# A change to a kernel

A Trainium2 kernel in Tile. Each change is traced through the code before it is run; then its result is given, and at the end why.

## The inputs

From the reference program:

~~~python
D_MODEL = 1024
BATCH = 1
SEQ = 256
DEPTH = 2
MOBA_HEADS = 8
MOBA_HEAD_DIM = 64
MOBA_BLOCK = 256
MOBA_TOPK = 3
MOBA_Q_CHUNK = 32
RET_HEADS = 4
RET_DK = 64
RET_DV = 128
RET_CHUNK = 256
SSD_D_INNER = 512
SSD_HEAD_DIM = 64
SSD_HEADS = SSD_D_INNER // SSD_HEAD_DIM
SSD_GROUPS = 2
SSD_STATE = 128
SSD_CONV = 4
SSD_CHUNK = 256
SSD_XBC = SSD_D_INNER + 2 * SSD_GROUPS * SSD_STATE
SB_HEADS = 8
SB_HEAD_DIM = 64
SB_Q_BLOCK = 128
MOBA_W = MOBA_HEADS * MOBA_HEAD_DIM
RET_W = RET_HEADS * RET_DV
SB_W = SB_HEADS * SB_HEAD_DIM
N_BRANCH = 4
BRANCH_W = 512
IN_SIZES = (MOBA_W, MOBA_W, MOBA_W,
            RET_HEADS * RET_DK, RET_HEADS * RET_DK, RET_W, RET_W,
            SSD_D_INNER, SSD_XBC, SSD_HEADS,
            SB_W, SB_W, SB_W,
            N_BRANCH * D_MODEL)
IN_WIDTH = int(sum(IN_SIZES))
SPLIT_POINTS = tuple(int(p) for p in np.cumsum(IN_SIZES)[:-1])
D_FF = 2816
N_EXPERTS = 8
TOP_K = 2
D_FF_EXPERT = 3584
N_DENSE = (DEPTH + 1) // 2
LN_EPS = 1e-5
~~~

The reference program's inputs, by name, type and shape:

~~~text
x: float32 [1, 256, 1024]
c: float32 [1, 1024]
w_ada: float32 [2, 1024, 6144]
b_ada: float32 [2, 6144]
w_in: float32 [2, 1024, 10248]
conv_w: float32 [2, 4, 1024]
conv_b: float32 [2, 1024]
dt_bias: float32 [2, 8]
a_log: float32 [2, 8]
d_skip: float32 [2, 8]
ssm_norm_g: float32 [2, 512]
ret_gn_g: float32 [2, 512]
ret_gn_b: float32 [2, 512]
w_br: float32 [2, 4, 512, 1024]
w_out: float32 [2, 1024, 1024]
ln1_g: float32 [2, 1024]
ln1_b: float32 [2, 1024]
ln2_g: float32 [2, 1024]
ln2_b: float32 [2, 1024]
ffn_w_gu: float32 [1, 1024, 5632]
ffn_w_down: float32 [1, 2816, 1024]
router_w: float32 [1, 1024, 8]
router_b: float32 [1, 8]
expert_w_gu: float32 [1, 8, 1024, 7168]
expert_w_down: float32 [1, 8, 3584, 1024]
~~~

## The kernel

This version passes the check below. Parts that the changes do not touch are left out, as marked.

~~~python
from contextlib import ExitStack
import numpy as np
import concourse.bass as bass
import concourse.tile as tile
from concourse import mybir
from concourse._compat import with_exitstack
F32 = mybir.dt.float32
F32R = mybir.dt.float32r
I32 = mybir.dt.int32
U32 = mybir.dt.uint32
AF = mybir.ActivationFunctionType
ALU = mybir.AluOpType
AX = mybir.AxisListType
PSUM = bass.MemoryType.PSUM
P = 128
D = 1024
DEPTH = 2
NE = 8
FF = 2816
FE = 3584
ALPHA = (2.0 * DEPTH) ** 0.25
LN_EPS = 1e-5
NORM_EPS = 1e-6
NEG = -1e30
CAP = 128
OFF = dict(mq=0, mk=512, mv=1024, rq=1536, rk=1792, rv=2048, rg=2560, sz=3072, xbc=3584,
# ... lines 27 to 32 stand in the diff
    WIN_T[_n] = [(_i + 2 * j, _i + 2 * j + 1) for j in range(_c)]
    _i += 2 * _c
for _n, _c in N_ORDER:
    WIN_N[_n] = [(_i + 2 * j, _i + 2 * j + 1) for j in range(_c)]
    _i += 2 * _c
NWIN = _i
C_ID, C_M3, C_NT, C_AL, C_IO, C_NEG, C_DEC, C_END = np.cumsum(
    [0, 128, 384, 128, 384, 257, 1, 1536]).tolist()
S_C, S_CW, S_CB, S_DS, S_NG, S_GG, S_GB, S_L1G, S_L1B, S_L2G, S_L2B, S_DTB, S_AL, S_SDT, S_BA, S_END = np.cumsum(
    [0, 8, 32, 8, 4, 4, 4, 4, 8, 8, 8, 8, 8, 8, 64, 48]).tolist()
def shape_constants():
    p = np.arange(P)[:, None]
    f = np.arange(P)[None, :]
    c = np.zeros((P, C_END), np.float64)
# ... lines 47 to 52 left out
    c[:, C_AL:C_AL + 128] = np.where(f <= p, f - p, NEG)
    c[:, C_AL + 128:C_AL + 256] = f - p - 128
    c[:, C_AL + 256:C_AL + 384] = np.where(f <= p, f - p, NEG)
    for h in range(4):
        lg = np.log(1.0 - 2.0 ** (-5.0 - h))
        o = C_DEC + 384 * h
        c[:, o:o + 128] = np.where(f >= p, np.exp(np.maximum(f - p, 0) * lg), 0.0)
        c[:, o + 128:o + 256] = np.exp((f + 128 - p) * lg)
        c[:, o + 256:o + 384] = c[:, o:o + 128]
    c[:, C_IO:C_IO + 257] = np.arange(257)[None, :]
    return c.astype(np.float32)
def pack(inp):
    a = {k: np.asarray(v) for k, v in inp.items()}
    cont = np.ascontiguousarray
    o = {}
    o["x"] = cont(a["x"][0])
    o["xT"] = cont(a["x"][0].T.reshape(8, P, 256).transpose(1, 0, 2))
    wa = a["w_ada"].reshape(DEPTH, D, 2, 3, 8, P)[:, :, :, 0:2]
    o["adaT"] = cont(wa.transpose(0, 2, 4, 5, 3, 1).reshape(DEPTH, 2, 8, P, 2048))
    wa = a["w_ada"].reshape(DEPTH, 4, 2, P, 2, 3, D)[:, :, :, :, :, 2]
    o["adaR"] = cont(wa.transpose(0, 4, 1, 3, 2, 5).reshape(DEPTH, 2, 4, P, 2048))
    o["c"] = cont(a["c"])
    o["bada"] = cont(a["b_ada"])
    def ttile(w):
        return w.reshape(-1, 4, P, w.shape[1] // 512, 4, P).transpose(3, 0, 2, 4, 1, 5).reshape(-1, P, 2048)
    def ntile(w, kk):
        k, n = w.shape
        kh = k // P // kk
        return w.reshape(kh, kk, P, n // 512, 512).transpose(3, 0, 2, 1, 4).reshape(-1, P, 2048)
    win = []
    for l in range(DEPTH):
        w = a["w_in"][l]
        parts = [ttile(w[:, OFF[n]:OFF[n] + 512 * c]) for n, c in T_ORDER]
# ... lines 86 to 91 stand in the diff
    o["fgu"] = cont(gu.transpose(4, 0, 2, 5, 3, 1, 6).reshape(FF // P, P, 2048))
    dn = a["ffn_w_down"][0].reshape(FF // 256, 2, P, 2, 512).transpose(3, 0, 2, 1, 4).reshape(FF // 256, 2, P, 1024)
    o["fdn"] = cont(dn.transpose(0, 2, 1, 3).reshape(FF // 256, P, 2048))
    eg = a["expert_w_gu"][0].reshape(NE, 2, 4, P, 2, FE // 512, 512)
    o["egu"] = cont(eg.transpose(0, 5, 4, 1, 3, 2, 6).reshape(NE, FE // 512, 2, 2, P, 2048))
    o["edn"] = cont(a["expert_w_down"][0].reshape(NE, FE // 256, 2, P, D).transpose(0, 1, 3, 2, 4)
                    .reshape(NE, FE // 256, P, 2048))
    def col(v):
        return v.reshape(-1, P).T
    sm = np.zeros((DEPTH, P, S_END), np.float32)
    for l in range(DEPTH):
        s = sm[l]
        s[:, S_C:S_C + 8] = col(a["c"][0])
        s[:, S_CW:S_CW + 32] = a["conv_w"][l].reshape(4, 8, P).transpose(2, 1, 0).reshape(P, 32)
        s[:, S_CB:S_CB + 8] = col(a["conv_b"][l])
        s[:, S_DS:S_DS + 4] = col(np.repeat(a["d_skip"][l], 64))
# ... lines 108 to 116 left out
        s[:, S_SDT:S_SDT + 64] = a["w_in"][l][:, OFF["sdt"]:OFF["sdt"] + 8].reshape(8, P, 8).transpose(1, 0, 2).reshape(P, 64)
        s[:, S_BA:S_BA + 48] = col(a["b_ada"][l])
    o["sm"] = sm
    rt = np.zeros((P, 72), np.float32)
    rt[:, :64] = a["router_w"][0].reshape(8, P, NE).transpose(1, 0, 2).reshape(P, 64)
    rt[:, 64:] = a["router_b"][0][None, :]
    o["rt"] = rt
    o["lnp"] = cont(np.stack([np.stack([a[n][l] for n in ("ln1_g", "ln1_b", "ln2_g", "ln2_b")]) for l in range(DEPTH)]))
    o["cst"] = shape_constants()
    return o
@with_exitstack
def trunk(ctx: ExitStack, tc: tile.TileContext, I, out, dbg=None):
# ... lines 129 to 131 left out
    cp = ctx.enter_context(tc.tile_pool(name="cp", bufs=1))
    xp = ctx.enter_context(tc.tile_pool(name="xp", bufs=1))
    hp = ctx.enter_context(tc.tile_pool(name="hp", bufs=1))
    rowp = ctx.enter_context(tc.tile_pool(name="rowp", bufs=1))
    st = ctx.enter_context(tc.tile_pool(name="st", bufs=1))
    pm = ctx.enter_context(tc.tile_pool(name="pm", bufs=4, space=PSUM))
    px = ctx.enter_context(tc.tile_pool(name="px", bufs=4, space=PSUM))
    def tap(name, t):
        if dbg is not None and name in dbg:
# ... lines 141 to 143 left out
    def xbank():
        return px.tile([P, 512], F32, name="mx")
    order = []
    def add(aps):
        order.extend((ap, None) for ap in aps)
    def ada_T(l, part):
        return [(I["adaT"][l, part, j], ada_cols(l, part, j)) for j in range(8)]
    def ada_R(l, part):
        return [(I["adaR"][l, part, i], ada_row(l, part, i)) for i in range(4)]
    def weave(start, at, every, chunks):
        for k, c in enumerate(chunks):
            order.insert(start + at + k * (every + 1), c)
    def add_mixer(l):
# ... lines 157 to 169 stand in the diff
            if nm in WIN_T:
                if not (l == 0 and nm in ("bq", "bk")):
                    add(win[i] for q in WIN_T[nm] for i in q)
            else:
                add(win[i] for i in WIN_N[nm][0])
        for i, n in enumerate(BRANCHES):
            gs = [[win[j] for j in WIN_T["gates"][2 * n + c]] for c in range(2)]
            ys = [[I["wbr"][l, n, c]] for c in range(2)]
# ... lines 178 to 186 stand in the diff
        add(I["fdn"][f] for f in range(FF // 256))
        weave(start, *WFF, ada_T(1, 0) + ada_R(1, 0))
        add_mixer(1)
        state["experts"] = len(order)
        add_experts()
        hls.extend(i for i, o in enumerate(order) if o[1] is None)
    def add_experts():
        prev = None
        for e in range(NE):
            for f in range(FE // 512):
                add(I["egu"][e, f, gu, kh] for gu in range(2) for kh in range(2))
                if prev is not None:
                    add(prev)
                prev = [I["edn"][e, 2 * f + i] for i in range(2)]
        add(prev)
    raws, again, parts, hls, aside = {}, {}, {}, [], {}
    state = dict(dma=0, half=0, done=0, mix=0, st2=None, raw=0, ring=0)
    RAW, RAW2, HALVES, AHEAD = 3, 5, 5, 3
    def emit_dma(n=1):
        for _ in range(n):
            i = state["dma"]
            if i == len(order):
                return
            for t, ap in aside.pop(i, ()):
                nc.sync.dma_start(t, ap)
            if state["st2"] is not None and state["ring"] % (RAW + RAW2) < RAW2:
# ... lines 213 to 219 stand in the diff
                nc.sync.dma_start(raw, order[i][0])
            raws[i] = raw
            state["dma"] += 1
            state["ring"] += 1
            if hasattr(order[i][1], "prep"):
                order[i][1].prep()
    def emit_into(alloc, last=0):
        i, pieces = state["dma"], alloc()
        n = 2048 // len(pieces)
        for j, t in enumerate(pieces):
            nc.sync.dma_start(t, order[i][0][:, j * n:(j + 1) * n])
# ... lines 231 to 233 left out
    def pop_raw(i):
        raws.pop(i)
        again.pop(i, emit_dma)()
    def raw_upto(i):
        while state["raw"] < i:
            n = state["raw"]
            if order[n][1] is not None:
                order[n][1](raws[n])
                pop_raw(n)
            state["raw"] += 1
    def split_upto(q):
        while state["half"] <= min(q, 2 * len(hls) - 1):
            q0 = state["half"]
            i, h = hls[q0 // 2], q0 % 2
            raw_upto(i)
            hi = st.tile([P, 1024], F32R, name="whi", bufs=HALVES)
            lo = st.tile([P, 1024], F32R, name="wlo", bufs=HALVES)
            if isinstance(raws[i], tuple):
                m = len(raws[i]) // 2
                src = raws[i][h * m:(h + 1) * m]
            else:
                n = 512 if q0 in (0, 2 * len(hls) - 1) else 1024
                src = [raws[i][:, c:c + n] for c in range(h * 1024, (h + 1) * 1024, n)]
            n = 1024 // len(src)
            for j, raw in enumerate(src):
                c = slice(j * n, (j + 1) * n)
                act.activation(hi[:, c], raw, AF.Copy)
# ... lines 261 to 267 stand in the diff
            state["half"] += 1
    evacs = []
    tasks = []
    def flush():
        for e in evacs[:]:
            i = evacs.index(e)
            if callable(e):
                e = evacs[i] = e()
            if not hasattr(e, "send") or next(e, "end") == "end":
                evacs.pop(i)
    def flush_all():
        while evacs:
            flush()
    def step():
        if tasks:
            try:
                next(tasks[0])
            except StopIteration:
                tasks.pop(0)
    def drain():
        while tasks:
            step()
    def half(fs):
        q = state["done"]
        split_upto(q)
        flush()
        split_upto(q + AHEAD)
        for f in fs(*parts.pop(q)):
            f()
        state["done"] += 1
        step()
        if q - state["mix"] in EXTRA[state["mix"] > 0]:
            step()
    def by_token(fs, end):
# ... lines 302 to 310 left out
        for i, h in ((0, 1), (0, 2), (1, 1), (1, 2), (2, 1), (3, 1), (2, 2), (3, 2)):
            for f in fs(h, i, *parts[q + i]):
                f()
            if h == 2:
                parts.pop(q + i)
# ... lines 316 to 321 left out
    def part_banks():
        return [ps[:, 0:n1 - n0] for ps, (t, n0, n1) in zip((bank(), bank(), xbank()), PART)]
    def mm3(ps, a, b, start, stop, **kw):
        def f():
            pe.matmul(ps, a[0], b[0], start=start, stop=False, **kw)
            pe.matmul(ps, a[0], b[1], start=False, stop=False, **kw)
            pe.matmul(ps, a[1], b[0], start=False, stop=stop, **kw)
        return f
    def sub(pair, *idx):
        return tuple(t[idx] for t in pair)
    def split(hi, lo, src):
        act.activation(hi, src, AF.Copy)
        dve.tensor_sub(lo, src, hi.bitcast(F32))
# ... lines 335 to 341 stand in the diff
    x = [xp.tile([P, D], F32, name=f"x{t}") for t in range(2)]
    xT = I["xT"].rearrange("p k t -> p (k t)")
    one = cp.tile([P, 1], F32, name="one")
    pool.memset(one, 1.0)
    nhalf = cp.tile([P, 16], F32, name="nhalf")
    pool.memset(nhalf, -0.5)
    ident = cst[:, C_ID:C_ID + 128]
    pick = cp.tile([40, 8], F32R, name="pick")
    mask3 = cst[:, C_M3:C_M3 + 384]
    U = cst[:, C_M3:C_M3 + 128]
    ONE = one.to_broadcast([P, P])
    NT = cst[:, C_NT:C_NT + 128]
# ... lines 354 to 364 stand in the diff
    A0, B0 = (cp.tile([P, 8], F32, name=n) for n in ("A0", "B0"))
    def ada_cols(l, part, j):
        def f(raw):
            if j == 0:
                modT[l, part] = cp.tile([P, 2, 8], F32, name=f"mod{l}{part}")
            m = modT[l, part]
            for i in range(2):
                r = raw[:, i * D:(i + 1) * D]
                dve.scalar_tensor_tensor(r, r, 1.0, crow, op0=ALU.mult, op1=ALU.mult, accum_out=m[:, i, j:j + 1])
            bias = sm[l][:, S_BA + 24 * part:S_BA + 24 * part + 16].rearrange("p (i j) -> p i j", i=2)
# ... lines 375 to 398 stand in the diff
                step()
            acc = modrow["acc"] = rowp.tile([P, D], F32, name="acc", bufs=1)
            pool.memset(acc, 0.0)
            o = (3 * part + 2) * D
            nc.gpsimd.dma_start(acc[0:1, :], I["bada"][l:l + 1, o:o + D])
        def f(raw):
            acc = modrow["acc"]
            for k in range(2):
                dve.scalar_tensor_tensor(acc, raw[:, k * D:(k + 1) * D], cact[:, 2 * i + k:2 * i + k + 1], acc,
                                         op0=ALU.mult, op1=ALU.add)
            if i == 3:
                modrow.pop("acc")
# ... lines 411 to 418 left out
    def row_end(l, part, acc):
        t = rowp.tile([P, D], F32, name="grow", bufs=2)
        pbs = [xbank() for _ in range(2)]
        for i, pb in enumerate(pbs):
# ... lines 423 to 425 left out
        for i, pb in enumerate(pbs):
# ... lines 427 to 439 left out
    def ln_part(ps, grow, t, n0, n1):
        cs = slice(n0, n1)
# ... lines 442 to 445 left out
    def ln_first(pss, grow):
        for t in range(2):
            ln_part(pss[t], grow, t, 0, 512)
# ... lines 449 to 455 left out
    def ln_fin(t, mv=None):
        mv = mv or ln_stat(t)
        for c in range(2):
            cs = slice(c * 512, (c + 1) * 512)
            dve.tensor_scalar(x[t][:, cs], x[t][:, cs], mv[:, 0:1], mv[:, 3:4], op0=ALU.subtract, op1=ALU.mult)
    def ln_last(pss, grow, AB):
        def end(part):
            ln_part(pss[part], grow, *PART[part])
            if part != 1:
                ln_fin(PART[part][0])
            if part == 2:
                hT = state["hT"] = new_hT()
                modulate(hT, 0, transposes(0), *AB)
                row = state.pop("row")
                next(row)
                modulate(hT, 1, transposes(1), *AB)
                next(row)
        return end
    def transposes(t):
        pts = []
        for kh in range(2):
            pts.append(xbank())
# ... lines 478 to 481 left out
    def modulate(hT, t, pts, A, B):
        for kh in range(2):
            h32 = rowp.tile([P, 4, 128], F32, name="h32", bufs=2)
            for j in range(4):
                k = 4 * kh + j
                act.activation(h32[:, j], pts[kh][:, j * 128:(j + 1) * 128], AF.Identity, scale=A[:, k:k + 1],
                               bias=B[:, k:k + 1])
            h = sub(hT, A_, slice(4 * kh, 4 * kh + 4), slice(t * 128, t * 128 + 128))
            if t:
                dve.tensor_copy(h[0], h32)
            else:
                act.activation(h[0], h32, AF.Copy)
            dve.tensor_sub(h[1], h32, h[0].bitcast(F32))
    def lnrow(l, i, pool_):
        t = pool_.tile([P, D], F32, name="lnrow", bufs=2)
        nc.gpsimd.dma_start(t, I["lnp"][l, i:i + 1, :].to_broadcast([P, D]))
        return t
    def load_rows():
        nc.gpsimd.dma_start(cst[0:8, C_NT:C_NT + 512], I["lnp"][1].rearrange("i (c n) -> (i c) n", c=2))
    def row_half(ps, i, c):
        r = 2 * i + c
        pe.matmul(ps, ident[0:8, r:r + 1].to_broadcast([8, P]), cst[0:8, C_NT:C_NT + 512], start=True, stop=True)
# ... lines 504 to 508 left out
    def units_N(a, nchunk, evac):
        pss = [bank() for _ in range(2)]
        for i in range(nchunk):
            for h in range(2):
                k0 = 4 * i + 2 * h
                half(lambda hi, lo: [mm3(pss[t], sub(a, A_, k0 + k, slice(t * 128, t * 128 + 128)),
                                         sub((hi, lo), A_, slice(k * 512, (k + 1) * 512)),
                                         k0 + k == 0, k0 + k == 4 * nchunk - 1)
                                     for t in range(2) for k in range(2)])
        evacs.append(lambda: evac(pss))
    def mixer(l, hT, mp):
        s = sm[l]
        def a4(dt=F32):
            return mp.tile([P, 1024], dt, name="a4", bufs=9)
        def w3():
            return mp.tile([P, 384], F32, name="w3", bufs=6)
        def part_T(pss, kh, k1, rhs, evac=None):
            for h in range(2):
                half(lambda hi, lo: [mm3(pss[h][:, f * 256:(f + 1) * 256],
                                         sub((hi, lo), A_, slice((4 * f + k) * 128, (4 * f + k + 1) * 128)),
                                         sub(rhs, A_, 4 * kh + k), kh == 0 and k == 0 and f == 0,
                                         4 * kh + k == k1, skip_group_check=True)
                                     for f in range(2) for k in range(4)])
                if evac is not None:
                    evacs.append(lambda h=h: evac(pss[h], h))
        def unit_T(evac, pss=None):
# ... lines 535 to 541 stand in the diff
            t = a4()
            scale = 0.125 if name in ("bq", "mq", "rq") else 1.0
            def ev(ps, h):
                o = t[:, h * 512:(h + 1) * 512]
                if name in ("sz", "rg"):
                    act.activation(o, ps, AF.Silu)
                elif scale == 1.0 or (name == "rq" and h == 1):
                    dve.tensor_copy(o, ps)
                else:
                    act.activation(o, ps, AF.Copy, scale=scale)
                if h == 1:
                    ready.add(name)
            unit_T(ev, pss)
            return t.rearrange("p (f t) -> p f t", t=256)
        def proj_N(name):
            t = a4()
            def ev(pss):
                act.activation(t[:, 0:512], pss[0], AF.Copy)
                dve.tensor_copy(t[:, 512:1024], pss[1])
                ready.add(name)
            units_N(hT, 2, ev)
# ... lines 563 to 565 left out
        def values(o, p, v, ws):
            for j in range(2):
                pe.matmul(o[64 * j:64 * j + 64, :], v[:, 0, 128 * p + 64 * j:128 * p + 64 * j + 64], ws[j][:, 0:256],
                          start=True, stop=False, skip_group_check=True)
            for j in range(2):
                pe.matmul(o[64 * j:64 * j + 64, 128:256], v[:, 1, 128 * p + 64 * j:128 * p + 64 * j + 64],
                          ws[j][:, 256:384], start=False, stop=True, skip_group_check=True)
# ... lines 573 to 580 left out
        T = {}
        ready = set()
        state["mix"] = state["done"]
        def need(*names):
            while not all(n in ready for n in names):
                yield
        def conv_evac(j):
            def ev(ps, h):
# ... lines 589 to 605 left out
                act.activation(acc, acc, AF.Silu)
                if j == 1 and h == 1:
                    ready.add("xbc")
            return ev
        def ssd_task():
            yield from need("xbc")
# ... lines 612 to 620 left out
            ps = xbank()
            for k in range(8):
                mm3(ps[0:8, 0:256], sub(wdt, A_, slice(k * 8, k * 8 + 8)), sub(hT, A_, k), k == 0, k == 7)()
            split(two[0:8], two[32:40], ps[0:8, 0:256])
            yield
            ps = xbank()
# ... lines 627 to 630 left out
            bc = lambda t: t[:, None, :].to_broadcast([P, 2, 8])
# ... lines 632 to 640 left out
            for g in range(2):
                ps = xbank()
# ... lines 643 to 646 left out
                cbt.append(t)
# ... lines 648 to 659 left out
            ps = xbank()
# ... lines 661 to 665 left out
            for t in range(2):
                ps = xbank()
                for i in range(4):
                    pe.transpose(ps[:, i * 128:(i + 1) * 128], xs_[:, i, t * 128:t * 128 + 128], ident)
                dve.tensor_mul(xdt[:, t].rearrange("p (h d) -> p h d", h=8), ps.rearrange("p (h d) -> p h d", h=8),
                               dt[:, t * 8:t * 8 + 8].unsqueeze(2).to_broadcast([P, 8, 64]))
            yield
            ps = xbank()
# ... lines 674 to 679 left out
            def rows(h):
                ps = bs[h] = xbank()
                pe.matmul(ps[:, 0:256], pick[:, h:h + 1].to_broadcast([40, P]), two, start=True, stop=True)
            def decay(h):
                ps = bs.pop(h)
                e = es[h] = w3()
                dve.tensor_scalar(e[:, 0:256], ps[:, 0:256], cn[:, h:h + 1], 0.0, op0=ALU.subtract, op1=ALU.min)
                dve.tensor_scalar(e[:, 256:384], ps[:, 128:256], cn[:, 8 + h:9 + h], 0.0,
                                  op0=ALU.subtract, op1=ALU.min)
                act.activation(e, e, AF.Exp)
                pool.tensor_tensor(e, e, cbt[h // 4], op=ALU.mult)
            def out_(h):
                if h % 2:
                    bs[h] = xbank()[:, 0:256]
                    values(bs[h], h // 2, xdt, (es.pop(h - 1), es.pop(h)))
            def skip(h):
                if h % 2:
                    q = h // 2
                    dve.scalar_tensor_tensor(y[:, q], xs_[:, q, :], s[:, S_DS + q:S_DS + q + 1], bs.pop(h),
# ... lines 699 to 701 left out
        def ssd_end():
# ... lines 703 to 710 left out
            ps = xbank()
            for t in range(2):
                for g in range(2):
                    for j in range(2):
                        pe.matmul(ps[:, 2 * t + g:2 * t + g + 1], ysq[:, 2 * g + j, t * 128:t * 128 + 128], one,
# ... lines 716 to 721 left out
            ps = xbank()
            for t in range(2):
                for g in range(2):
                    pe.matmul(ps[:, g * 256 + t * 128:g * 256 + t * 128 + 128],
                              rr[:, 2 * t + g:2 * t + g + 1].to_broadcast([P, P]), ident, start=True, stop=True)
# ... lines 727 to 734 left out
        def sb_task():
            yield from need("bq", "bk", "bv")
            bq, bk, bv = T["bq"], T["bk"], T["bv"]
# ... lines 738 to 743 left out
            def scores(p):
                zz[p] = [xbank()[:, 0:384] for _ in range(2)]
                for j in range(2):
                    qh, kh = head(bq, 2 * p + j), head(bk, 2 * p + j)
                    pe.matmul(zz[p][j][:, 0:256], kh[:, 0:128], qh, start=True, stop=True)
                for j in range(2):
                    qh, kh = head(bq, 2 * p + j), head(bk, 2 * p + j)
                    pe.matmul(zz[p][j][:, 256:384], kh[:, 128:256], qh[:, 128:256], start=False, stop=True,
                              skip_group_check=True)
            def soft(p):
                LL[p] = []
                for z in zz[p]:
# ... lines 756 to 758 left out
                    LL[p].append((m, L))
# ... lines 760 to 766 left out
            def sums(p):
                for z, (m, L) in zip(zz[p], LL.pop(p)):
                    pe.matmul(z[:, 0:256], NT, L[:, 0:256], start=False, stop=True, skip_group_check=True)
                    pe.matmul(z[:, 128:256], NEGO, L[:, 256:384], start=False, stop=True, skip_group_check=True)
                    pe.matmul(z[:, 256:384], NT, L[:, 256:384], start=False, stop=True, skip_group_check=True)
            def weights(p):
                ww[p] = []
                for z in zz[p]:
# ... lines 775 to 779 left out
                    ww[p].append(w)
            def out_(p):
                values(zz[p][0][:, 0:256], p, bv, ww.pop(p))
            def end(p):
                split(o[0][:, p], o[1][:, p], zz.pop(p)[0][:, 0:256])
# ... lines 785 to 787 left out
        def moba_task():
# ... lines 789 to 792 left out
            def scores(p):
                ps_[p] = [xbank() for _ in range(2)]
                hd = [(head(mq, 2 * p + j), head(mk, 2 * p + j)) for j in range(2)]
                for sc, (qh, kh) in zip(ps_[p], hd):
                    pe.matmul(sc[:, 0:128], qh[:, 0:128], kh[:, 0:128], start=True, stop=True)
                for sc, (qh, kh) in zip(ps_[p], hd):
                    pe.matmul(sc[:, 128:384], qh[:, 128:256], kh, start=True, stop=True)
            def most(p):
                tt[p] = []
                for j, sc in enumerate(ps_.pop(p)):
# ... lines 803 to 807 left out
                    tt[p].append((t, m))
# ... lines 809 to 817 left out
            def turn(p):
                ps_[p] = [xbank() for _ in range(2)]
                for pt, (t, m) in zip(ps_[p], tt.pop(p)):
                    for j in range(3):
                        pe.transpose(pt[:, j * 128:(j + 1) * 128], t[:, j * 128:(j + 1) * 128], ident)
            def keep(p):
                tt[p] = [w3() for _ in range(2)]
                for i, (w, pt) in enumerate(zip(tt[p], ps_.pop(p))):
# ... lines 826 to 829 left out
            def out_(p):
                ps_[p] = xbank()[:, 0:256]
                values(ps_[p], p, mv, tt.pop(p))
            def end(p):
                split(o[0][:, p], o[1][:, p], ps_.pop(p))
# ... lines 835 to 837 left out
        def ret_task():
# ... lines 839 to 844 left out
            def scores(p):
                ps_[p] = [xbank() for _ in range(2)]
                ww[p] = []
                for j in range(2):
                    h = 2 * p + j
                    w = w3()
                    nc.gpsimd.dma_start(w, I["cst"][:, C_DEC + 384 * h:C_DEC + 384 * h + 384])
                    ww[p].append(w)
                hd = [(head(rq, 2 * p + j), head(rk, 2 * p + j)) for j in range(2)]
                for ps, (qh, kh) in zip(ps_[p], hd):
                    pe.matmul(ps[:, 0:256], kh[:, 0:128], qh, start=True, stop=True)
                for ps, (qh, kh) in zip(ps_[p], hd):
                    pe.matmul(ps[:, 256:384], kh[:, 128:256], qh[:, 128:256], start=True, stop=True)
            def decay(p):
                for w, ps in zip(ww[p], ps_.pop(p)):
                    dve.tensor_mul(w, ps[:, 0:384], w)
            def out_(p):
                ps_[p] = [xbank() for _ in range(2)]
                for j, (po, w) in enumerate(zip(ps_[p], ww.pop(p))):
# ... lines 864 to 867 left out
            def stat(p):
                for j, po in enumerate(ps_[p]):
# ... lines 870 to 876 left out
            def norm(p):
                for j, po in enumerate(ps_.pop(p)):
                    for q in range(2):
                        i = 4 * p + 2 * j + q
                        dve.tensor_scalar(xn[:, 2 * p + j, q], po[:, q * 128:(q + 1) * 128], rmv[:, i, 0:1],
                                          rmv[:, i, 3:4], op0=ALU.subtract, op1=ALU.mult)
# ... lines 883 to 887 left out
            def turn(p):
                ps_[p] = xbank()
# ... lines 890 to 892 left out
            def gain(p):
                ob = obs[p] = mp.tile([P, 2, 260], F32, name="pad", bufs=2)[:, :, 0:256]
                pt = ps_.pop(p)
                for j in range(2):
                    h = 2 * p + j
                    act.activation(ob[:, j], pt[:, j * 256:j * 256 + 256], AF.Identity,
                                   scale=s[:, S_GG + h:S_GG + h + 1], bias=s[:, S_GB + h:S_GB + h + 1])
                dve.tensor_mul(ob, ob, rg[:, 2 * p:2 * p + 2])
            def end(p):
                split(o[0][:, 2 * p:2 * p + 2], o[1][:, 2 * p:2 * p + 2], obs.pop(p))
                if p == 1:
                    ready.add(("o", 1))
            yield from pipeline((turn, gain, end), 2, 2)
        tasks.extend((ssd_task(), sb_task(), moba_task(), ret_task(), ssd_end()))
        early = {}
# ... lines 908 to 916 stand in the diff
            else:
                T[nm] = proj_N(nm)
        def flush_to(n):
            flush_all()
            while ("o", n) not in ready:
                step()
        mg = a4()
        mg = [mg, a4()]
        mT = None
        def gates(n, c):
            sg = []
            def ev(pg, h):
                q = mp.tile([P, 512], F32, name="sg", bufs=4)
                act.activation(q, pg, AF.Tanh, scale=0.5)
                sg.append(q)
# ... lines 932 to 947 left out
        for i, n in enumerate(BRANCHES):
# ... lines 949 to 951 left out
            else:
# ... lines 953 to 955 left out
                if l == 1:
                    tasks.append(route_cols(A, B))
# ... lines 958 to 962 left out
    def project(l, mT, AB):
        units_N(mT, 2, lambda pss: ln_first(pss, modrow[l, 0]))
        pss = part_banks()
        def fs(p, i, hi, lo):
            t, n0, n1 = PART[p]
            return [mm3(pss[p], sub(mT, A_, 2 * i + k, slice(t * 128, t * 128 + 128)),
                        sub((hi, lo), A_, slice(k * 512 + n0 - 512, k * 512 + n1 - 512)),
                        i == 0 and k == 0, i == 3 and k == 1) for k in range(2)]
        by_token(fs, route_last(pss, modrow[l, 0]) if l else ln_last(pss, modrow[l, 0], AB))
    def ffn(hT, fp, nxt):
        nf = FF // P
        hh = (fp.tile([P, nf, 256], F32R, name="fhi"), fp.tile([P, nf, 256], F32R, name="flo"))
        for f2 in range(nf // 2):
            pss = [bank() for _ in range(2)]
            for kh in range(2):
                for h in range(2):
                    half(lambda hi, lo: [mm3(pss[h][:, q * 256:(q + 1) * 256],
                                             sub((hi, lo), A_, slice((4 * q + k) * 128, (4 * q + k + 1) * 128)),
                                             sub(hT, A_, 4 * kh + k), kh == 0 and k == 0 and q == 0,
                                             kh == 1 and k == 3, skip_group_check=True)
                                         for q in range(2) for k in range(4)])
                    def ev(ps=pss[h], f=2 * f2 + h):
                        g = fp.tile([P, 256], F32, name="fg", bufs=3)
                        act.activation(g, ps[:, 0:256], AF.Silu)
# ... lines 987 to 989 left out
                    if kh == 1:
                        evacs.append(ev)
        for c in range(2):
            tiles = PART if c else ((0, 0, 512), (1, 0, 512))
            pss = part_banks() if c else [bank() for t in range(2)]
            both = nf // 2 - 4 * c
            def fs(p, i, hi, lo):
                t, n0, n1 = tiles[p]
                return [mm3(pss[p], sub(hh, A_, 2 * i + kk, slice(t * 128, t * 128 + 128)),
                            sub((hi, lo), A_, slice(kk * 512 + n0 - 512 * c, kk * 512 + n1 - 512 * c)),
                            2 * i + kk == 0, 2 * i + kk == nf - 1) for kk in range(2)]
            for f2 in range(both):
                half(lambda hi, lo: [f for p in range(len(tiles)) for f in fs(p, f2, hi, lo)])
            if c == 0:
                evacs.append(ln_first(pss, modrow[0, 1]))
            else:
                by_token(lambda p, i, hi, lo: fs(p, both + i, hi, lo), ln_last(pss, modrow[0, 1], nxt()))
# ... lines 1007 to 1012 left out
    def route_cols(A, B):
        w = rt[:, 0:64].rearrange("p (k e) -> p k e", k=8)
        u = rowp.tile([P, 2, 8, NE], F32, name="h32", bufs=2)
        su = cp.tile([P, 2, NE], F32, name="su")
        dve.tensor_mul(RA, w, A.unsqueeze(2).to_broadcast([P, 8, NE]))
        dve.tensor_mul(u[:, 0], w, B.unsqueeze(2).to_broadcast([P, 8, NE]))
# ... lines 1019 to 1022 left out
        ps = xbank()
        pe.matmul(ps[:, 0:16], ONE, su.rearrange("p i e -> p (i e)"), start=True, stop=True)
        dve.tensor_add(rb, ps[:, 0:8], rt[:, 64:72])
        dve.tensor_copy(NS, ps[:, 8:16])
    def route_last(pss, grow):
# ... lines 1028 to 1030 left out
        def evac(t):
            xt = R["xt"] = rowp.tile([P, D], F32, name=("crow", "acc")[t], bufs=1)
            for c, pt in enumerate(R.pop("pts")):
                act.activation(xt[:, c * 512:(c + 1) * 512], pt, AF.Copy)
        def logits(t):
            if t == 0:
                R["pl"] = xbank()
# ... lines 1038 to 1043 left out
        def first():
            yield
            turn(0)
            evac(0)
# ... lines 1048 to 1052 left out
        def end(part):
            ln_part(pss[part], grow, *PART[part])
            if part == 0:
                tasks.insert(0, first())
# ... lines 1057 to 1060 left out
            xs = state["xs"] = [tuple(q[:, u * D:(u + 1) * D] for q in xs) for u in range(2)]
            turn(1)
            act.activation(xs[0][0], x[0], AF.Copy)
            evac(1)
# ... lines 1065 to 1075 left out
            for row, ps in zip(gr, gp):
# ... lines 1077 to 1079 left out
    def moe(l, mp, Acol, Bcol):
        emit_into(lambda: (rowp.tile([P, D], F32, name="grow", bufs=2),
# ... lines 1082 to 1087 left out
        emit_into(lambda: tuple(rowp.tile([P, D], F32, name=n, bufs=1) for n in ("crow", "acc")), state["experts"] + LASTS[2])
# ... lines 1089 to 1092 left out
        for j, o in enumerate((o1, o2)):
            dve.tensor_tensor(o, iota[:, None, 0:8].to_broadcast([P, 2, 8]), sc[:, :, j:j + 1].to_broadcast([P, 2, 8]),
# ... lines 1095 to 1097 left out
        ps = xbank()
        pe.matmul(ps[:, 0:16], U, r[:, 5, :], start=True, stop=False, skip_group_check=True)
        pe.matmul(ps[:, 8:16], ONE, msk[:, 0], start=False, stop=True, skip_group_check=True)
        dve.tensor_mul(pos1, ps[:, 0:16].rearrange("p (t e) -> p t e", t=2), msk)
        G = {}
        def gather(e0, base):
            dsp = mp.tile([P, 2, 2, P], F32R, name="dsp", bufs=2)
            for t in range(2):
                dve.tensor_tensor(dsp[:, t], iota[:, None, base + 1:base + 1 + P].to_broadcast([P, 2, P]),
                                  pos1[:, t, e0:e0 + 2].unsqueeze(2).to_broadcast([P, 2, P]), op=ALU.is_equal)
# ... lines 1108 to 1113 left out
            for k2 in range(4):
                ps = xbank()
# ... lines 1116 to 1124 left out
                h32 = rowp.tile([P, 2, 2, P], F32, name="h32", bufs=2)
                for kk in range(2):
                    k = 2 * k2 + kk
                    src = ps[:, kk * 256:kk * 256 + 256].rearrange("p (j s) -> p j s", j=2)
                    act.activation(h32[:, :, kk], src, AF.Identity, scale=Acol[:, k:k + 1], bias=Bcol[:, k:k + 1])
                for j in range(2):
                    o = sub(gh[j], A_, slice(2 * k2, 2 * k2 + 2))
                    dve.tensor_copy(o[0], h32[:, j])
                    dve.tensor_sub(o[1], h32[:, j], o[0].bitcast(F32))
# ... lines 1134 to 1136 left out
            if e0 == 0 and base == 0:
                yield "first"
            for j in range(2):
                pt = xbank()
# ... lines 1141 to 1151 left out
        def late():
# ... lines 1153 to 1158 left out
            dve.tensor_mul(comb, o1, w1.to_broadcast([P, 2, 8]))
            dve.tensor_mul(o2, o2, w2.to_broadcast([P, 2, 8]))
# ... lines 1161 to 1164 left out
            ps = xbank()
# ... lines 1166 to 1173 left out
        def residual():
            gr, bp = state["rows"]
            for c in range(2):
                cs = slice(c * 512, (c + 1) * 512)
# ... lines 1178 to 1180 left out
            bp.append(row_half(xbank(), 1, 1))
            br = [rowp.tile([P, 512], F32, name="lnt", bufs=2) for _ in range(2)]
            for c in range(2):
                cs = slice(c * 512, (c + 1) * 512)
# ... lines 1185 to 1190 left out
        def scatter(pd, q, cs):
            y32 = []
            for c in range(2):
                y32.append(rowp.tile([P, 512], F32, name="lnt", bufs=2))
                dve.scalar_tensor_tensor(y32[c], pd[c], cs, modrow[l, 1][:, c * 512:(c + 1) * 512], op0=ALU.mult, op1=ALU.mult)
            for c in range(2):
# ... lines 1197 to 1200 left out
                for t in range(2):
                    ps = xbank()
                    cl = slice(c * 512, (c + 1) * 512)
# ... lines 1204 to 1207 left out
        def turn(hid, g, n):
            for _ in range(n):
                yield
            pt = xbank()
# ... lines 1212 to 1214 left out
        def gate_up(e, f):
# ... lines 1216 to 1218 left out
            for gu in range(2):
                ps = bank()
                for kh in range(2):
                    for h in range(2):
                        k0 = 4 * kh + 2 * h
                        half(lambda hi, lo: [mm3(ps, sub(gh, A_, k0 + k), sub((hi, lo), A_, slice(k * 512, (k + 1) * 512)),
                                                 k0 + k == 0, k0 + k == 7) for k in range(2)])
                def ev(ps=ps, gu=gu):
                    if gu == 0:
                        act.activation(g, ps, AF.Silu)
# ... lines 1229 to 1231 left out
                evacs.append(ev)
            return hid
        def down(pd, f, hid):
            for k in range(4):
                half(lambda hi, lo: [mm3(pd[c], sub(hid, A_, k), sub((hi, lo), A_, slice(c * 512, c * 512 + 512)),
                                         4 * f + k == 0, 4 * f + k == FE // P - 1) for c in range(2)])
        rows = []
        def last_rows():
            for i in (2, 3):
                t = rowp.tile([P, D], F32, name=("crow", "acc")[i % 2], bufs=1)
                for c in range(2):
                    act.activation(t[:, c * 512:(c + 1) * 512], row_half(xbank(), i, c), AF.Copy)
                    yield
                rows.append(t)
        def down_last(pd, f, hid, q, cs):
            def prods(c, k, hi, lo):
                return mm3(pd[c], sub(hid, A_, k), sub((hi, lo), A_, slice(c * 512, c * 512 + 512)),
                           False, 4 * f + k == FE // P - 1)
            for k in range(4):
                half(lambda hi, lo: [prods(c, k, hi, lo) for c in range(2)])
# ... lines 1252 to 1255 left out
            z = st.tile([P, 2048], F32, name="raw", bufs=RAW)
            CL = [slice(c * 512, (c + 1) * 512) for c in range(2)]
            Z = [[z[:, (2 * t + c) * 512:(2 * t + c + 1) * 512] for c in range(2)] for t in range(2)]
            def center(y, mv, t, c):
                dve.scalar_tensor_tensor(Z[t][c], y, mv[:, 0:1], g[:, CL[c]], op0=ALU.subtract, op1=ALU.mult)
# ... lines 1261 to 1288 left out
        def all_experts(base):
            first = gather(0, base)
            for v in first:
                if v == "first":
                    break
            if base == 0:
                tasks.extend((late(), residual()))
            tasks.append(first)
            nf = FE // 512
            prev, pd = None, None
            def finish(prev):
                nonlocal pd
                e, f, hid = prev
                if f == 0:
                    pd = [xbank() for c in range(2)]
# ... lines 1304 to 1307 left out
                if f == nf - 1:
                    tasks.append(scatter(pd, G[e][1], G[e][2]))
            for e in range(NE):
                for f in range(nf):
                    if base == 0 and (e, f) == (NE - 2, 3):
                        tasks.append(last_rows())
                    if f == 1 and e % 2 == 1 and e + 1 < NE:
                        tasks.append(gather(e + 1, base))
# ... lines 1316 to 1320 left out
            drain()
            finish(prev)
        all_experts(0)
        if OVERFLOW:
            most = nc.values_load(cnti[0:1, 0:1], min_val=0, max_val=256)
            with tc.If(most > CAP):
                del order[:]
                add_experts()
                del hls[:]
                hls.extend(range(len(order)))
                state.update(dma=0, half=0, done=0, raw=0)
# ... lines 1332 to 1339 stand in the diff
    hT = hT0 = new_hT()
    for l in range(DEPTH):
        s = sm[l]
        def after_ffn():
            return affine_cols(f"c{l}", s[:, S_L2G:S_L2G + 8], s[:, S_L2B:S_L2B + 8],
                               modT[l + 1, 0][:, 1], modT[l + 1, 0][:, 0])
        with tc.tile_pool(name=f"mix{l}", bufs=1, reuse_waits="tile") as mp:
            mT, A, B = mixer(l, hT, mp)
        with tc.tile_pool(name=f"ff{l}", bufs=1, reuse_waits="tile") as fp:
            if l == 1:
                state.update(st2=fp, ring=0)
# ... lines 1351 to 1358 left out
            hT = state.pop("hT", None)
            if l == 0:
                ln_affine(lnrow(l, 0, fp), lnrow(l, 1, fp))
                for t in range(2):
                    tap(f"x1_{l}_{t}", x[t])
                ffn(hT, fp, after_ffn)
                hT = state.pop("hT")
                ln_affine(lnrow(l, 2, fp), lnrow(l, 3, fp))
                for t in range(2):
                    tap(f"x2_{l}_{t}", x[t])
            else:
                moe(l, fp, A, B)
PLAN = ("bq", "bk", "bv", "mq", "mk", "mv", "rq", "rv", "rg", "sz")
BRANCHES = (3, 0, 1, 2)
PRE = 4
# ... lines 1374 to 1384 stand in the diff
    packed = pack(inputs)
    nc = _bacc.Bacc("TRN2", target_bir_lowering=False, num_devices=1)
    arrays, args = {}, {}
    for name in _INS:
        a = packed[name]
        arrays[f"in_{name}_dram"] = a
        args[name] = nc.dram_tensor(f"in_{name}_dram", a.shape, mybir.dt.from_np(a.dtype), kind="ExternalInput").ap()
    out = nc.dram_tensor("out_0_dram", (256, D), F32, kind="ExternalOutput").ap()
    with tile.TileContext(nc) as tc:
        trunk(tc, args, out)
    r = _run(nc, [arrays], core_ids=[0])
    return r.results[0]["out_0_dram"].reshape(1, 256, D)
~~~

## The check

Each version is built for the chip and then run in the instruction-level simulator with its race detector on. The run must end, and the outputs must be finite and agree with the reference within bounds. A version can fail by a data race, a semaphore race, a deadlock, NaN or inf, wrong values, a read of memory that it has not written, or a refusal by the build. The simulator fills memory that was never written with NaN and refuses most reads of bytes that still belong to an earlier tile. Tile gives a tile its slot at its first write; tiles of one tag take their slots in the order in which the code first writes them, while other ready work may be reordered; a deadlock over slots is found when the kernel is built. The race detector takes semaphore waits and drains, with what follows from them, as order. Queue order serves between TensorE's matmuls and transposes, except in the row-tile case below; on another engine it does not order a compute instruction's write after an earlier compute instruction's read, whatever the distance. It also counts as data races, when nothing orders them, two engines on one PSUM bank and 32-partition quadrant, reads included; two matmuls from different row tiles of one tiling mode into one bank and quadrant; and two Pool instructions in which different Q7 cores both read or both write the same 16 partitions, the cores being counted from each operand's start partition. A wait on an engine's compute instruction covers its earlier compute instructions. Most reads of SBUF or PSUM bytes last written under another tensor's name are refused, padding included.

## Change 1, to the kernel above

~~~diff
--- before.py
+++ after.py
@@ -27,6 +27,7 @@
            sdt=4608, bq=4616, bk=5128, bv=5640, gates=6152)
 T_ORDER = [("xbc", 2), ("sz", 1), ("rg", 1), ("bq", 1), ("bk", 1), ("mq", 1), ("mk", 1), ("rq", 1), ("gates", 8)]
 N_ORDER = [("bv", 1), ("mv", 1), ("rv", 1)]
+FIRST = [("xbc", 2), ("bq", 1), ("bk", 1)]
 WIN_T, WIN_N = {}, {}
 _i = 0
 for _n, _c in T_ORDER:
@@ -86,6 +87,8 @@
         parts += [ntile(w[:, OFF[n]:OFF[n] + 512 * c], 4) for n, c in N_ORDER]
         win.append(np.concatenate(parts))
     o["win"] = cont(np.stack(win))
+    w = a["w_in"][0]
+    o["wk"] = cont(np.concatenate([w[:, OFF[n]:OFF[n] + 512 * c] for n, c in FIRST], 1).reshape(8, P, 2048))
     o["wbr"] = cont(np.stack([np.stack([ttile(a["w_br"][l, n]) for n in range(4)]) for l in range(DEPTH)]))
     o["wout"] = cont(np.stack([ntile(a["w_out"][l], 4) for l in range(DEPTH)]))
     gu = a["ffn_w_gu"][0].reshape(2, 4, P, 2, FF // 256, 2, P)
@@ -157,13 +160,9 @@
         start = len(order)
         win = I["win"][l]
         if l == 0:
-            pairs = [WIN_T["xbc"][0], WIN_T["xbc"][1], WIN_T["bq"][0], WIN_T["bk"][0]]
-            a = ada_T(0, 0)[4:]
-            for n, q in zip(MIXIN, pairs):
-                add([win[q[0]]])
-                order.extend(a[:n])
-                del a[:n]
-            add(win[q[1]] for q in pairs)
+            for k, a in enumerate(ada_T(0, 0)):
+                order.append(a)
+                add([I["wk"][k]])
         else:
             add(win[i] for q in WIN_T["xbc"] for i in q)
         for nm in PLAN:
@@ -178,9 +177,8 @@
             for q in (gs[0], ys[0], gs[1], ys[1]) if i < 3 else (gs[0], gs[1], ys[0], ys[1]):
                 add(q)
         add(I["wout"][l, i] for i in range(4))
-        weave(start + (4 if l == 0 else 0), *WMX[l], (ada_R(l, 0) if l == 0 else []) + ada_T(l, 1) + ada_R(l, 1))
+        weave(start + (8 if l == 0 else 0), *WMX[l], (ada_R(l, 0) if l == 0 else []) + ada_T(l, 1) + ada_R(l, 1))
     def build_order():
-        order.extend(ada_T(0, 0)[:4])
         add_mixer(0)
         start = len(order)
         add(I["fgu"][f] for f in range(FF // P))
@@ -213,7 +211,7 @@
                 raw = state["st2"].tile([P, 2048], F32, name="raw2", bufs=RAW2)
             else:
                 raw = st.tile([P, 2048], F32, name="raw", bufs=RAW)
-            if i in (3, 4, len(order) - 1):
+            if i in (0, 1, len(order) - 1):
                 for h in range(2):
                     nc.sync.dma_start(raw[:, h * 1024:(h + 1) * 1024], order[i][0][:, h * 1024:(h + 1) * 1024])
             else:
@@ -261,7 +259,6 @@
                 while later:
                     later.pop()()
                 dve.tensor_sub(lo[:, c], raw, hi[:, c].bitcast(F32))
-                late_lo()
             parts[q0] = (hi, lo)
             if h == 1:
                 pop_raw(i)
@@ -335,7 +332,7 @@
     A_ = slice(None)
     sm = [cp.tile([P, S_END], F32, name=f"sm{l}") for l in range(DEPTH)]
     crow = rowp.tile([P, D], F32, name="crow", bufs=1)
-    nc.sync.dma_start(crow[0:1, :], I["c"])
+    nc.scalar.dma_start(crow, I["c"].to_broadcast([P, D]))
     nc.scalar.dma_start(sm[0], I["sm"][0])
     cst = cp.tile([P, C_DEC], F32, name="cst")
     rt = cp.tile([P, 72], F32, name="rt")
@@ -354,11 +351,9 @@
     NEGO = cst[:, C_NEG:C_NEG + 1].to_broadcast([P, P])
     ALI = cst[:, C_AL:C_AL + 384]
     iota = cst[:, C_IO:C_IO + 257]
-    for i in range(2):
-        ps = xbank()
-        pe.matmul(ps, one[0:1, :].to_broadcast([1, P]), crow[0:1, i * 512:(i + 1) * 512], start=True, stop=True)
-        act.activation(crow[:, i * 512:(i + 1) * 512], ps, AF.Silu)
     cact = cp.tile([P, 8], F32, name="cact")
+    act.activation(cact[:, 0:1], one, AF.Silu)
+    act.activation(crow, crow, AF.Silu)
     act.activation(cact, sm[0][:, S_C:S_C + 8], AF.Silu)
     modT = {}
     modrow = {}
@@ -375,24 +370,20 @@
             if (l, part) == (0, 0):
                 dve.scalar_tensor_tensor(A0[:, j:j + 1], m[:, 1, j:j + 1], 1.0, bias[:, 1, j:j + 1], op0=ALU.add, op1=ALU.add)
                 dve.tensor_add(B0[:, j:j + 1], m[:, 0, j:j + 1], bias[:, 0, j:j + 1])
-                late_lo()
                 def modulate():
                     h32 = rowp.tile([P, 256], F32, name="h32", bufs=2)
                     act.activation(h32, x[j // 4][:, (j % 4) * 256:(j % 4 + 1) * 256], AF.Identity, scale=A0[:, j:j + 1],
                                    bias=B0[:, j:j + 1])
                     act.activation(hT0[0][:, j], h32, AF.Copy)
-                    los.append((hT0[1][:, j], h32, hT0[0][:, j].bitcast(F32)))
-                if j % 4 == 3:
+                    pool.tensor_tensor(hT0[1][:, j], h32, hT0[0][:, j].bitcast(F32), op=ALU.subtract)
+                if j:
                     later.append(modulate)
                 else:
                     modulate()
             elif j == 7:
                 dve.tensor_add(m, m, bias)
         return f
-    los, later = [], []
-    def late_lo():
-        while los:
-            dve.tensor_sub(*los.pop())
+    later = []
     def ada_row(l, part, i):
         def prep():
             while len(modrow) < 2 * l + part:
@@ -535,7 +526,20 @@
             if pss is None:
                 pss = [bank() for _ in range(2)]
                 part_T(pss, 0, 7, hT)
-            part_T(pss, 1, 7, hT, evac)
+                part_T(pss, 1, 7, hT, evac)
+            else:
+                for h in range(2):
+                    evacs.append(lambda h=h: evac(pss[h], h))
+        def first_T(pss):
+            n = len(pss) // 2
+            for k in range(8):
+                for i in range(2):
+                    half(lambda hi, lo: [mm3(pss[n * i + f // 2][:, f % 2 * 256:f % 2 * 256 + 256],
+                                             sub((hi, lo), A_, slice(f * 128, f * 128 + 128)), sub(hT, A_, k),
+                                             k == 0 and f % 2 == 0, k == 7, skip_group_check=True)
+                                         for f in range(2 * n)])
+                    if k == 7:
+                        yield
         def unit_y(o, evac):
             part_T([bank() for _ in range(2)], 0, 3, o, evac)
         def proj_T(name, pss=None):
@@ -908,9 +912,12 @@
         if l == 0:
             for nm in ("xbc0", "xbc1", "bq", "bk"):
                 early[nm] = [bank() if nm[0] == "x" else xbank() for _ in range(2)]
-                part_T(early[nm], 0, 7, hT)
+            first = first_T([ps for pss in early.values() for ps in pss])
+            next(first)
         for j in range(2):
             unit_T(conv_evac(j), early.get(f"xbc{j}"))
+            if l == 0 and j == 0:
+                next(first)
         for nm in PLAN:
             if nm in WIN_T:
                 T[nm] = proj_T(nm, early.get(nm))
@@ -1332,8 +1339,8 @@
                 emit_dma(RAW + RAW2)
                 all_experts(CAP)
     build_order()
-    aside[2] = [(x[0], xT[:, 0:D])]
-    aside[5] = [(x[1], xT[:, D:2 * D])]
+    aside[1] = [(x[0], xT[:, 0:D])]
+    aside[7] = [(x[1], xT[:, D:2 * D])]
     aside[14] = [(cst, I["cst"][:, 0:C_DEC])]
     aside[24] = [(sm[1], I["sm"][1]), (rt, I["rt"])] + [(x[t], I["x"][t * P:(t + 1) * P, :]) for t in range(2)]
     emit_dma(RAW)
@@ -1374,11 +1381,10 @@
 WMX = (13, 2), (14, 2)
 WFF = 2, 2
 OUTS = ((0, 0), (1, 0), (0, 1), (1, 1))
-MIXIN = 0, 0, 0, 4
-EXTRA = (24, 44, 45, 46), (46, 56)
+EXTRA = (20, 22, 24, 26, 28, 44, 45, 46), (46, 56)
 LASTS = 38, 40, 250
 OVERFLOW = True
-_INS = ["x", "xT", "c", "adaT", "adaR", "bada", "win", "wbr", "wout", "fgu", "fdn", "egu", "edn", "sm", "rt", "lnp", "cst"]
+_INS = ["x", "xT", "c", "adaT", "adaR", "bada", "win", "wk", "wbr", "wout", "fgu", "fdn", "egu", "edn", "sm", "rt", "lnp", "cst"]
 def kernel(**inputs):
     import concourse.bacc as _bacc
     from concourse.bass_utils import run_bass_kernel_spmd as _run
~~~

### Trace

1. The hunks, in order.
- FIRST and `o["wk"]`: a new DRAM input made of xbc, bq and bk columns, [8, 128, 2048].
- `add_mixer`, `weave`, `build_order`: for l=0 the order becomes ada0, wk0, ada1, wk1, and so on.
- `emit_dma`: the split transfers become entries 0, 1 and the last.
- `split_upto`, `ada_cols`: `late_lo` and `los` go; Pool writes `hT0[1]`; modulation is deferred for every j>0.
- `crow`: a broadcast DMA on the scalar queue and an in-place Silu replace two matmuls and two px banks. One early Silu is written into `cact[:, 0:1]`.
- `unit_T`, `first_T`, call site: all eight early banks accumulate k by k.
- `aside` 1 and 7; EXTRA; `_INS`.

2. Packing. FIRST has widths 1024+512+512 = 2048, and `reshape(8, P, 2048)` of a [1024, 2048] array makes tile k rows 128k..128k+127. `add([I["wk"][k]])` gives one raw [128, 2048] each. Half 0 is xbc, columns 0..1023; half 1 is bq then bk. `_INS` has "wk", so `args` holds it. Shapes agree.

3. Order length. Before: 4 ada, then 4 weights, 4 ada and 4 weights, 16 entries, with `start` 4 and weave base 4+4+13 = 21. After: 8 pairs, 16 entries, `start` 0 and base 0+8+13 = 21. So indices from 16 on are unchanged, and `aside[14]`, `aside[24]` and `state["experts"]` keep their places.

4. Bank mapping. `[ps for pss in early.values() for ps in pss]` lists xbc0[0], xbc0[1], xbc1[0], xbc1[1], bq[0], bq[1], bk[0], bk[1]; n=4. For i=0, f=5: bank index 2 is xbc1[0], columns 256:512, weight columns 640..767, which is block 1 of xbc1. In the replaced code `pss[h]` held blocks 2h and 2h+1 of a 512-wide unit, from `ttile`. For i=1, f=7: index 7 is bk[1], columns 256:512, weight block 7 of the second half, the last bk block. Both agree.

5. Does the start flag harm a neighbour in its bank? `k == 0 and f % 2 == 0` starts once per bank, on f even. The Trainium skill's PSUM page says that a first matmul clears the bits of the whole 2 KiB bank and that a later one without it overwrites where the bit is clear. At k=0, f odd comes after its even partner on TensorE, so its first product overwrites its 256 columns and the other two add. At k=1..7 nothing starts. The sum over k=0..7 is complete at k=7.

6. Is `hT[:, k]` written before the matmul that reads it? First trip: q=0, `raw_upto(1)` runs ada 0, which calls `modulate()` at once, writing both `hT0[0][:, 0]` and `hT0[1][:, 0]`. Then half 0 splits and the matmuls follow. Middle: k=4 uses q=8; half 8 is wk4 (order 9), whose `raw_upto(9)` runs ada 4 and appends its modulation; the loop `while later: later.pop()()` runs it after that half's first hi copy. The split of half 8 precedes the matmuls of q=8. Last: ada 7 is order 14, wk7 order 15, half 14; the same. At most one entry waits at a time, so popping from the end does no reordering.

7. Are x bytes there? x[0] comes at `aside[1]`, inside `emit_dma(RAW)` covering entries 0, 1, 2, before any processing. x[1] comes at `aside[7]`; ada 4 is order 8, whose raw exists only after entry 7 was emitted. The reload of x at `aside[24]` is emitted when a raw near 21 is popped, well after ada 7's modulation. Tile orders that write after the reads.

8. Raw and split slots. Three raws: entries 0, 1, 2 go out first, each pop emits the next. q=0 runs to `split_upto(3)`, consuming entries 0..3; entry 3 is emitted by `pop_raw(0)`. whi/wlo: halves q..q+3 are live, 4 of 5. Entries 0 and 1 arrive in two 1024-column DMAs covering the tile, and half 0 is cut at 512. No slot waits on a later read.

9. Pool's new instruction. `pool.tensor_tensor(hT0[1][:, j], h32, hT0[0][:, j].bitcast(F32), op=ALU.subtract)`: all three operands are SBUF, [128, 256], from partition 0, so each Q7 core keeps its own partitions. GpSimd has no PSUM access by the skill's PSUM page, and none is asked. The output is F32R, as the DVE form's was; printed code shows Pool `tensor_tensor` on F32 only, so a dtype refusal cannot be excluded from the lines, though nothing points to one. h32 has two slots; the third write waits for Pool's read of the first, emitted earlier.

10. crow and cact. `I["c"]` is [1, 1024]; the broadcast fills all 128 partitions before the Silu reads them. `one` is memset earlier. `cact[:, 0:1]` is overwritten by the full Silu; Tile tracks that write after write. The removed matmuls took px banks only temporarily.

11. Generator and evacuation. The first `next(first)` stops after k=7, i=0, q=14; xbc0's two evacuations are queued. The second call runs q=15, whose `flush()` evacuates xbc0, then yields, so no StopIteration. xbc1, bq and bk are queued without halves. bv's first half, q=16, flushes all of them before its matmuls write new pm banks, and its `step()` comes later, so `ssd_task` asks for px banks after the bq and bk reads are emitted. `need("xbc")` keeps the task from taking a ninth bank earlier. Evac order xbc0, xbc1, bq, bk, hence the a4 first-write order among them, is as before.

12. Could the shifted tasks exhaust a4, w3 or px? Before, xbc was flushed at q=12: through q=28 that gave 17 steps plus one extra, 18. Now it is flushed at q=16: 13 steps plus extras at 20, 22, 24, 26, 28, again 18. From q=28 the schedule coincides. Before that the task only lags. Through q=28 the projections have first-written xbc's tiles, bq, bk, bv, mq, mk: about seven of nine a4 slots if xbc takes two (its lines are left out). The first woven ada row is entry 21; its fourth, entry 30, comes near q=35, after the coincidence.

13. Leftovers. No printed `late_lo` or `los` use survives. For l=1, `early` is empty, so `unit_T` takes the full `part_T` path. No new SBUF tile is made.

14. Forecast. No fault was met. The riskiest access is TensorE's read of `hT[:, k]`, closed by `while later: later.pop()()` running inside the split that `half` demands first. Residual doubt lies in Pool's F32R output and left-out a4 users. A pass is expected.

Verdict before the run: it passes the check (chance of passing: 85 in 100).

### Result

The version passed the check. It also gave the right result on a Trainium2 chip.

## Why change 1 passed

A near version deadlocked:

~~~text
DeadlockException: Deadlock detected!
Tile a4_1556 (needed by I-1685, InstActivation from kernel.py::551) is waiting for a slot of tag 'a4' (without tag= or offset=, a tile's tag is its name) of pool 'mix0' (bufs=9); all of that tag's slots are held by a4_1045, a4_1205, a4_1319, a4_1452, a4_701, a4_702, a4_703, a4_855, a4_990.
Tile raw_1734 (needed by I-1735, InstDMACopy from kernel.py::218) is waiting for a slot of tag 'raw' (without tag= or offset=, a tile's tag is its name) of pool 'st' (bufs=3); all of that tag's slots are held by raw_1565, raw_1639, raw_1688.
[cut]
~~~

From that version to this one:

~~~diff
--- before.py
+++ after.py
@@ -1382,5 +1382,5 @@
 WFF = 2, 2
 OUTS = ((0, 0), (1, 0), (0, 1), (1, 1))
-EXTRA = (24, 44, 45, 46), (46, 56)
+EXTRA = (20, 22, 24, 26, 28, 44, 45, 46), (46, 56)
 LASTS = 38, 40, 250
 OVERFLOW = True
~~~

The weak place was tag `a4`, nine slots in pool `mix0`. The early banks now finish their sums only at q=14 (xbc) and q=15 (bq and bk), and xbc1's evacuations are queued after q=15, so xbc's last evacuation is flushed at q=16 instead of q=12, and `ssd_task`, held by `yield from need("xbc")`, starts four steps later. Tasks run one after another, so later releases of a4 tiles slip too.

`EXTRA` pays that back. By q=28 the old schedule gave 17 steps plus one extra, 18; the new one gives 13 plus five, 18. From there both coincide. When rg's first evacuation is flushed, at q=43, 32 task steps lie behind it in both.

The near version kept `(24, 44, 45, 46)`: 13 plus 1 is 14 at q=28, and 28 before that flush, four short. Its message has a4_1556 waiting on nine held tiles. Counted from the hunk headers, kernel.py::551 is `act.activation(o, ps, AF.Silu)` in `proj_T`, which serves rg and sz; it is likely rg's, the earlier of the two: a4_701, a4_702 and a4_703 fit bq, bk and bv, and a4_990, inside mq's halves, fits a task tile. Which release was stuck is not printed.

The deciding rule comes from the message and the check: a first write needs a free slot of its tag, and a slot cycle ends the build. The kernel before the change was protected by the earlier xbc flush.

The trace in hindsight. The forecast was right. Step 12 decided it: its 18 against 18 recounts correctly and is what the near version lacks.

Misjudged, though that access is ordered as step 6 says, is step 14's "The riskiest access is TensorE's read of `hT[:, k]`": the near run shows the a4 slots, governed by `EXTRA`, to be the place that breaks when one line differs.

Step 12's "about seven of nine a4 slots" rested on left-out lines. It also stopped at q=28, while the near version stalls at a later first write; there the coincidence of schedules, not the tally, closes the question.

The pass settles the doubt about Pool's F32R output, which the build accepted, and the one about left-out a4 users for this schedule.

To carry over. When a change delays the point at which queued tasks may start, count the task steps done before each later first write of a shared tag, and compare that count with the passing schedule.
